# A change to a kernel

A Trainium2 kernel in raw Bass. Each change is traced through the code before it is run; then its result is given, and at the end why.

## The inputs

From the reference program:

~~~python
D_MODEL = 1024
BATCH = 1
SEQ = 512
DEPTH = 2
GRID_W = 64
CTX_LEN = 256
EPS = 1e-6
RET_HEADS = 8
RET_DV = D_MODEL // RET_HEADS
RET_DK = RET_DV // 2
RET_CHUNK = 128
ROPE_BASE = 10000.0
CONF_WIDTH = D_MODEL // 2
CONF_TAPS = 31
HY_WIDTH = D_MODEL // 2
HY_ORDER = 2
HY_SHORT_TAPS = 3
HY_BANDS = 16
HY_EMB = 2 * HY_BANDS + 1
HY_HIDDEN = 64
HY_DECAY_SHORT_PCT = 0.3
HY_DECAY_LONG_PCT = 1.5
HY_DECAY_TARGET = 1e-2
PEER_HEADS = 8
PEER_NKEYS = 128
PEER_EXPERTS = PEER_NKEYS * PEER_NKEYS
PEER_DKEY = D_MODEL // PEER_HEADS
PEER_TOPK = 16
PEER_TOKEN_BLOCK = 128
N_BRANCH = 3
OFF_Q = 0
OFF_K = OFF_Q + RET_HEADS * RET_DK
OFF_V = OFF_K + RET_HEADS * RET_DK
OFF_G = OFF_V + RET_HEADS * RET_DV
OFF_CONF = OFF_G + RET_HEADS * RET_DV
OFF_HY = OFF_CONF + 2 * CONF_WIDTH
OFF_GATE = OFF_HY + (HY_ORDER + 1) * HY_WIDTH
IN_COLS = OFF_GATE + N_BRANCH * D_MODEL
kernel_name = "hybrid_retention_conformer_hyena_peer_dit"
~~~

The reference program's inputs, by name, type and shape:

~~~text
x: float32 [1, 512, 1024]
c: float32 [1, 1024]
ctx: float32 [1, 256, 1024]
c_ctx: float32 [1024]
ada_w: float32 [2, 1024, 6144]
ada_b: float32 [2, 6144]
norm1_g: float32 [2, 1024]
norm2_g: float32 [2, 1024]
w_in: float32 [2, 1024, 8704]
ret_decay_logit: float32 [2, 2, 8]
ret_gn_g: float32 [2, 1024]
w_br_ret: float32 [2, 1024, 1024]
conf_dw_w: float32 [2, 31, 512]
conf_dw_b: float32 [2, 512]
conf_ln_g: float32 [2, 512]
conf_ln_b: float32 [2, 512]
w_br_conf: float32 [2, 512, 1024]
hy_short_w: float32 [2, 3, 1536]
hy_short_b: float32 [2, 1536]
hy_w1: float32 [2, 33, 64]
hy_b1: float32 [2, 64]
hy_freq: float32 [2, 64]
hy_w2: float32 [2, 64, 64]
hy_b2: float32 [2, 64]
hy_w3: float32 [2, 64, 2048]
hy_b3: float32 [2, 2048]
hy_bias: float32 [2, 2, 512]
w_br_hy: float32 [2, 512, 1024]
w_out: float32 [2, 1024, 1024]
peer_wq: float32 [2, 1024, 1024]
peer_keys: float32 [2, 8, 2, 128, 64]
peer_u: float32 [2, 16384, 1024]
peer_v: float32 [2, 16384, 1024]
final_g: float32 [1024]
~~~

## The kernel

This version passes the check below. Parts that the changes do not touch are left out, as marked.

~~~python
import math
from contextlib import ExitStack
import numpy as np
import concourse.bass as bass
from concourse import mybir
F32 = mybir.dt.float32
U32 = mybir.dt.uint32
F32R = mybir.dt.float32r
ALU = mybir.AluOpType
ACT = mybir.ActivationFunctionType
AX = mybir.AxisListType
ds = bass.ds
P = 128
D = 1024
KC = D // P
SEQ, CTX = 512, 256
# ... lines 17 to 19 left out
HEADS, DK, DV = 8, 64, 128
TAPS, HALF = 31, 15
# ... lines 22 to 25 left out
TOPK = 16
# ... lines 27 to 37 left out
        self.sem = stack.enter_context(nc.semaphore(name))
        self.base = 0
    def at(self, n):
        return n + self.base
    def add(self, n):
        self.base += n
def build(nc, xT, cT, ctxT, final_g, ada, mix, peer_u, peer_uv, peer_rows, peer_v, par, hw1, hw2, hw3, keys, k_mats, k_rope,
          k_dec, k_decc, k_feat_x, k_feat_c, k_win_x, k_win_c, k_dft_x, k_dft_c, out):
    stack = ExitStack()
    with stack:
        M0 = -(-(14208 + NPAR + 265) // 8) * 8
        kept = stack.enter_context(nc.sbuf_tensor("kept", [P, M0], F32))
        sb_at = nc.sbuf_base - 4 * M0
        arena = stack.enter_context(nc.sbuf_tensor("arena", [P, 53200 - M0], F32))
        ps = stack.enter_context(nc.psum_tensor("psum", [P, 8, 512], F32))
        spec_d = nc.dram_tensor("spec_scratch", (2, 2, P, 4 * 2 * 512), F32, kind="Internal").ap()
        gate_d = nc.dram_tensor("gate_scratch", (NK, P, SEQ), F32, kind="Internal").ap()
        ctx_rows_d = nc.dram_tensor("ctx_rows_scratch", (2, P, D), F32, kind="Internal").ap()
        ctx_ids_d = nc.dram_tensor("ctx_ids_scratch", (2, P, P), U32, kind="Internal").ap()
        ctx_gates_d = nc.dram_tensor("ctx_gates_scratch", (2, P, P), F32, kind="Internal").ap()
        def new(name):
            return Count(nc, stack, name)
        loaded = [new(f"weights_loaded_{k}") for k in range(4)]
        blocks_done = new("blocks_done")
        bank_free = new("bank_free")
        gate_ready = new("gate_ready")
        consts_in = new("consts_loaded")
        store_done = new("store_done")
        pe_a, pe_b = new("pe_first"), new("pe_second")
# ... lines 67 to 74 stand in the diff
        w_gated, w_rounded, w_ready = new("w_gated"), new("w_rounded"), new("w_split")
        rows_out, columns_done = new("ada_rows_out"), new("ada_columns_done")
        root_ready = new("root_ready")
        gates_in = [new("gates_loaded_0"), new("gates_loaded_1")]
        rows_in = [new(f"expert_rows_loaded_{k}") for k in range(6)]
        gate_stored = [new("gate_half_stored_0"), new("gate_half_stored_1")]
        weighted, equal_ready = new("weighted_hots_ready"), new("equal_hots_ready")
        pe_c, turned = new("pe_third"), new("picks_turned")
        rows_free, dots_ready, gelu_ready = new("expert_rows_free"), new("dots_ready"), new("small_gelu_ready")
        ctx_in, ctx_free, ctx_gelu = new("ctx_slots_loaded"), new("ctx_rows_free"), new("ctx_gelu_ready")
        ctx_rows_in = [new(f"ctx_rows_loaded_{k}") for k in range(6)]
        short_begun = new("short_filter_begun")
        spectrum_made, spectrum_read = new("spectrum_made"), new("spectrum_read")
        hyena_out, odd_out = new("hyena_channels_out"), new("odd_half_out")
        a_ready, a_free, o_done = new("hidden_ready"), new("hidden_read"), new("outputs_done")
        def flat(at, n):
            return kept[:, at:at + n] if at < M0 else arena[:, at - M0:at - M0 + n]
        def area(at, *shape):
            n = int(np.prod(shape))
            v = flat(at, n)
            if len(shape) == 2:
                v = v.rearrange("p (a b) -> p a b", b=shape[1])
            if len(shape) == 3:
                v = v.rearrange("p (a b c) -> p a b c", b=shape[1], c=shape[2])
            return v
        T_OF = {"X": SEQ, "C": CTX}
        res_flat = {"X": area(0, 4096), "C": area(4096, 2048)}
        res = {s: v.rearrange("p (a t) -> p a t", t=T_OF[s]) for s, v in res_flat.items()}
        ctx_k = area(6144, 4, 256)
        ctx_v = area(7168, 2, 1024)
        ring = area(9216, 4, 1024)
        mats = area(13312, 7, 128)
        ident, rotate, mean_d, mean_c, mean_h, ones, iota = (mats[:, n, :] for n in range(7))
# ... lines 108 to 113 left out
        lg = area(o + 160, 16)
        lt = area(o + 176, 5, 16)
        fin_g = area(o + 256, 8)
        eps = area(o + 264, 1)
        SEG = {"X": 0, "C": 1}
# ... lines 119 to 130 left out
        tables = {"ada": ada, "mix": mix}
# ... lines 132 to 135 left out
        def block_of(entry):
            kind, l, n = entry
# ... lines 138 to 140 left out
        def load_ahead(eng, n):
            at, j = place[0] + 4, 0
            ahead = order[at:at + n]
            while j < len(ahead):
                kind, l, first = ahead[j]
# ... lines 146 to 148 left out
                if kind != "peer" and whole > 4:
                    with eng.Fori(0, whole // 4) as i:
                        for k in range(4):
                            eng.wait_ge(blocks_done.sem, blocks_done.at(4 * i + (j + k + 1)))
                            eng.dma_start(ring[:, k, :], tables[kind][l, ds(4 * i + (first + k), 1)].rearrange("o p n -> p (o n)"))\
                               .then_inc(loaded[k].sem, 16)
                else:
                    for k in range(whole):
                        eng.wait_ge(blocks_done.sem, blocks_done.at(j + k + 1))
                        eng.dma_start(ring[:, k, :], block_of(ahead[j + k])).then_inc(loaded[k].sem, 16)
# ... lines 159 to 165 left out
        def pe_linear(pe, first, n, act, T):
            with pe.Fori(0, n // 4) as i:
                for k in range(4):
                    pe.wait_ge(loaded[k].sem, loaded[k].at(16 * i + (4 * first + 16)))
                    pe.wait_ge(bank_free.sem, bank_free.at(4 * i + (first + k + 1)))
# ... lines 171 to 197 left out
        def skewed(eng, n, prepare, finish, begun, more, unrolled=False):
# ... lines 199 to 229 left out
        def gather_ctx(pool, table, bufs, first, end, freed=0):
# ... lines 231 to 236 left out
        def ctx_dots(dve, bufs, first, end, start=0, turns=0):
# ... lines 238 to 278 left out
                sp.dma_start(res_flat["X"], xT).then_inc(consts_in.sem, 16)
# ... lines 280 to 397 left out
        def stage_filters(l, s):
# ... lines 399 to 413 left out
            sq = area(a + 11264, 4, 512)
# ... lines 415 to 424 left out
            with nc.Block() as block:
# ... lines 426 to 488 left out
                def _(dve):
# ... lines 490 to 522 left out
                    for o in range(2):
                        dve.wait_ge(root_ready.sem, root_ready.at(o + 1))
# ... lines 525 to 527 left out
                    for o in range(2):
                        for kt in range(ne):
                            for r in range(2):
                                dve.wait_ge(pe_a.sem, pe_a.at(2 + 4 * nt + j + 1))
                                even, odd = parts[:, j % 2, 0, :], parts[:, j % 2, 1, :]
                                dve.scalar_tensor_tensor(even, ps[:, 2 * (j % 2), :], 1.0 / L, inv[:, o, :], ALU.mult, ALU.mult)
                                dve.scalar_tensor_tensor(odd, ps[:, 2 * (j % 2) + 1, :], 1.0 / L, inv[:, o, :],
                                                         ALU.mult, ALU.mult).then_inc(dve_b.sem, 1)
                                dve.drain()
                                dve.tensor_tensor(stage(o, kt, 0, r), even, odd, ALU.add)
                                dve.tensor_tensor(stage(o, kt, 1, r), even, odd, ALU.subtract).then_inc(spectrum_made.sem, 1)
# ... lines 539 to 553 left out
        def stage_norm(s, norm, dst, rs):
            T = T_OF[s]
            with nc.Block() as block:
                @block.scalar
                def _(act):
                    for kc in range(KC):
                        act.activation(dst[:, kc, :], res[s][:, kc, :], ACT.Square).then_inc(act_a.sem, 1)
                    act.wait_ge(pe_a.sem, pe_a.at(1))
                    act.activation(rs, ps[:, 7, 0:T], ACT.Sqrt, bias=eps).then_inc(root_ready.sem, 1)
                    for kc in range(KC):
                        act.wait_ge(dve_a.sem, dve_a.at(kc + 1))
                        if norm < 2:
                            act.activation(dst[:, kc, :], dst[:, kc, :], ACT.Identity,
                                           scale=amp[:, 2 * norm + SEG[s], kc:kc + 1],
                                           bias=mod[:, 24 * norm + kc, SEG[s]:SEG[s] + 1])
# ... lines 569 to 571 left out
                def _(pe):
# ... lines 573 to 575 left out
                    last.then_inc(pe_a.sem, 1)
                @block.vector
                def _(dve):
                    dve.wait_ge(root_ready.sem, root_ready.at(1))
                    dve.reciprocal(rs, rs)
                    dve.drain()
                    for kc in range(KC):
                        dve.tensor_tensor(dst[:, kc, :], res[s][:, kc, :], rs, ALU.mult).then_inc(dve_a.sem, 1)
# ... lines 584 to 587 left out
        def places(s):
# ... lines 589 to 592 left out
            m["qk"] = area(b + 4096, 8 * T)
# ... lines 594 to 596 left out
            m["k_dft"] = k_dft_x if s == "X" else k_dft_c
# ... lines 598 to 603 left out
            m["ret"] = b + 18552
# ... lines 605 to 609 left out
                                 split_tensor("z_hi" + s, r + 4096, 4, T), split_tensor("z_lo" + s, b + 22648, 4, T))
            return m
        both = {s: places(s) for s in ("C", "X")}
        def stage_project(s, m, full, beside=False):
            T, nt = m["T"], m["nt"]
            n_qk = 8 if full else 4
            total = 44 if full else 12
            off = 0 if full else 4
# ... lines 618 to 623 stand in the diff
            EARLY = P - LATE
            dots_of = shares(24, 8) + shares(40, 8, 24) + shares(24, 8, 64) + shares(EARLY - 88, 8, 88) + shares(LATE, 12, EARLY)
            with nc.Block() as block:
                @block.sync
                def _(sp):
                    if beside:
                        sp.dma_start(ctx_id, ctx_ids_d[1]).then_inc(ctx_in.sem, 16)
                        sp.dma_start(ctx_h, ctx_rows_d[1]).then_inc(ctx_in.sem, 16)
                    load_ahead(sp, total)
                if beside:
                    @block.gpsimd
                    def _(pool):
                        pool.wait_ge(ctx_in.sem, ctx_in.at(32))
                        gather_ctx(pool, peer_rows, bufs, 0, EARLY)
                        pool.wait_ge(bank_free.sem, bank_free.at(32 + 4))
                        gather_ctx(pool, peer_rows, late, EARLY, P, EARLY)
                @block.tensor
                def _(pe):
                    pe.wait_ge(dve_a.sem, dve_a.at(1))
                    pe_split_linear(pe, hi2, 0, 0, n_qk, (u_hi, u_lo), T)
                    with pe.Fori(0, 2) as i:
                        for k in range(4):
                            pe.wait_ge(loaded[k].sem, loaded[k].at(16 * i + (4 * n_qk + 16)))
                            pe.wait_ge(bank_free.sem, bank_free.at(4 * i + (n_qk + k + 1)))
# ... lines 648 to 655 left out
                def _(act):
                    def rounder(first, n0):
                        return lambda j, k: act_round_block(act, hi2, j + first, n0, k)
                    def sigmoid(first):
                        def finish(i, k):
                            act.wait_ge(blocks_done.sem, blocks_done.at(4 * i + (first + k + 1)))
                            act.wait_ge(bank_free.sem, bank_free.at(4 * i + (first + k + 1)))
# ... lines 663 to 672 left out
                        skewed(act, 12, rounder(32, 24), nothing, True, False)
                @block.vector
                def _(dve):
                    def rest(n0):
                        return lambda j, k: dve_rest_block(dve, hi2, j + n0, k)
                    def keep_qk(i, k):
                        dve.wait_ge(blocks_done.sem, blocks_done.at(4 * i + (k + 1)))
# ... lines 680 to 687 stand in the diff
                           .then_inc(bank_free.sem, 1)
                    cp_flat = m["cp"].rearrange("p a b -> p (a b)")
                    cstep = T + 2 * HALF
                    def keep_glu(i, k):
                        if k % 2:
                            dve.wait_ge(gate_ready.sem, gate_ready.at(2 * i + (8 + (k + 1) // 2)))
                            dve.tensor_tensor(cp_flat[:, ds(2 * cstep * i + (k // 2) * cstep + HALF, T)],
                                              ps[:, k - 1, 0:T], tmp[:, k, :], ALU.mult).then_inc(bank_free.sem, 2)
                    hp_flat = m["hp"].rearrange("p a b -> p (a b)")
                    hstep = T + 2
                    def with_dots(keep, first):
                        def finish(i, k):
                            keep(i, k)
                            at, end = dots_of[first + 4 * i + k]
                            if first < 32:
                                ctx_dots(dve, bufs, at, end)
                            else:
                                ctx_dots(dve, late, at, end, EARLY, EARLY // len(bufs))
                        return finish if beside else keep
                    def keep_hp(i, k):
                        dve.wait_ge(blocks_done.sem, blocks_done.at(4 * i + (32 + k + 1)))
                        dve.tensor_copy(hp_flat[:, ds(4 * hstep * i + k * hstep + 1, T)], ps[:, k, 0:T]).then_inc(bank_free.sem, 1)
# ... lines 710 to 744 left out
        def stage_rope(m):
            a = m["rest"]
            cos, sin, t = area(a, 512), area(a + 512, 512), area(a + 1024, 2, 512)
            qk = m["qk"]
            with nc.Block() as block:
                @block.sync
                def _(sp):
                    sp.dma_start(cos, k_rope[0]).then_inc(consts_in.sem, 16)
                    sp.dma_start(sin, k_rope[1]).then_inc(consts_in.sem, 16)
                @block.tensor
                def _(pe):
                    for n in range(8):
                        if n >= 2:
                            pe.wait_ge(dve_a.sem, dve_a.at(n - 1))
                        pe.matmul(ps[:, n % 2, :], rotate, qk[:, n * 512:(n + 1) * 512], start=True, stop=True)\
                          .then_inc(pe_a.sem, 1)
                @block.vector
                def _(dve):
                    dve.wait_ge(consts_in.sem, consts_in.at(32))
                    for n in range(8):
                        x = qk[:, n * 512:(n + 1) * 512]
                        dve.wait_ge(pe_a.sem, pe_a.at(n + 1))
                        dve.tensor_tensor(t[:, n % 2, :], ps[:, n % 2, :], sin, ALU.mult).then_inc(dve_a.sem, 1)
                        dve.tensor_tensor(x, x, cos, ALU.mult)
                        dve.drain()
                        dve.tensor_tensor(x, x, t[:, n % 2, :], ALU.add)
            consts_in.add(32)
            pe_a.add(8)
# ... lines 773 to 812 stand in the diff
                    sp.dma_start(lag, k_dec).then_inc(consts_in.sem, 16)
# ... lines 814 to 951 stand in the diff
            hs = area(a, 12, T)
            tmp, sq, rs = area(a + 6144, 4, T), area(a + 8192, 4, T), area(a + 10240, T)
            sg = sq
            short_w, short_b = par_of("hsw"), par_of("hsb")
            g = m["g"].rearrange("p (a t) -> p a t", t=T)
            mg = m["merged"].rearrange("p a t -> p (a t)")
            hc = m["hc"]
            cp_flat = m["cp"].rearrange("p a b -> p (a b)")
            step = T + 2 * HALF
            w, b = par_of("cdw"), par_of("cdb")
            lng, lnb = par_of("clg"), par_of("clb")
            with nc.Block() as block:
                @block.sync
                def _(sp):
                    sp.dma_start(m["fwd"].rearrange("p a b c -> p (a b c)"), m["k_dft"][0]).then_inc(consts_in.sem, 16)
                    load_ahead(sp, 16)
                @block.tensor
                def _(pe):
                    def merge_block(i, k):
                        pe.wait_ge(loaded[k].sem, loaded[k].at(16 * i + 16))
                        pe.wait_ge(bank_free.sem, bank_free.at(4 * i + (k + 1)))
# ... lines 973 to 977 left out
                    def mean_of(bank, x):
                        for c in range(CT4):
                            last = pe.matmul(ps[:, bank, 0:T], mean_c, x[:, c, :], start=c == 0, stop=c == CT4 - 1)
                        last.then_inc(pe_a.sem, 1)
# ... lines 982 to 986 left out
                    pe.wait_ge(dve_a.sem, dve_a.at(1))
# ... lines 988 to 993 left out
                def _(act):
                    def gate(i, k):
                        act.wait_ge(blocks_done.sem, blocks_done.at(4 * i + (k + 1)))
                        act.wait_ge(bank_free.sem, bank_free.at(4 * i + (k + 1)))
                        act.activation(tmp[:, k, :], ps[:, k, 0:T], ACT.Sigmoid).then_inc(gate_ready.sem, 1)
                    for c in range(12):
                        last = act.activation(hs[:, c, :], m["hp"][:, c, 0:T], ACT.Identity, scale=short_w[:, c:c + 1],
                                              bias=short_b[:, c:c + 1])
# ... lines 1002 to 1006 left out
                    act.wait_ge(dve_a.sem, dve_a.at(2))
                    act.activation(sq, hc, ACT.Square).then_inc(act_a.sem, 1)
                    act.wait_ge(pe_a.sem, pe_a.at(2))
                    act.activation(rs, ps[:, 5, 0:T], ACT.Sqrt, bias=eps).then_inc(root_ready.sem, 1)
                    gate(3, 2)
                    act.wait_ge(dve_a.sem, dve_a.at(3))
                    act.activation(sg, hc, ACT.Sigmoid).then_inc(act_a.sem, 1)
                @block.vector
                def _(dve):
                    def merge(i, k):
                        dve.wait_ge(blocks_done.sem, blocks_done.at(4 * i + (k + 1)))
                        dve.wait_ge(gate_ready.sem, gate_ready.at(2 * i + (k + 1) // 2))
                        dve.tensor_tensor(mg[:, ds(2 * T * i + (k // 2) * T, T)], ps[:, k, 0:T], tmp[:, k - 1, :], ALU.mult)\
                           .then_inc(bank_free.sem, 2)
# ... lines 1021 to 1038 left out
                    dve.drain().then_inc(dve_a.sem, 1)
                    merge(3, 1)
                    dve.wait_ge(pe_a.sem, pe_a.at(1))
                    dve.tensor_tensor(hc, hc, ps[:, 4, 0:T].unsqueeze(1).broadcast_to([P, 4, T]), ALU.subtract).then_inc(dve_a.sem, 1)
                    dve.wait_ge(short_begun.sem, short_begun.at(1))
                    short_tap(1)
                    dve.wait_ge(root_ready.sem, root_ready.at(1))
# ... lines 1046 to 1065 left out
        def stage_hyena(s, m, beside=False):
# ... lines 1067 to 1079 left out
            bias = par_of("hbias")
# ... lines 1081 to 1275 left out
        def stage_merge_others(s, m, beside=False):
# ... lines 1277 to 1284 left out
            with nc.Block() as block:
# ... lines 1286 to 1293 left out
                def _(pe):
                    def merge_block(i, n):
                        k, c, kind = n % 4, n // 3, n % 3
# ... lines 1297 to 1320 left out
                def _(act):
                    def gate(i, n):
                        if n % 3 < 2:
                            c, kind = n // 3, n % 3
                            act.wait_ge(blocks_done.sem, blocks_done.at(12 * i + (n + 1)))
                            act.activation(tmp[:, 2 * (c % 2) + kind, :], ps[:, 2 * (c % 2) + kind, 0:T], ACT.Sigmoid)\
                               .then_inc(gate_ready.sem, 1)
# ... lines 1328 to 1399 left out
        def stage_out(s, m):
            T = T_OF[s]
            def add(dve, i, k):
                x = res_flat[s][:, ds(4 * T * i + k * T, T)]
                gate = mod_flat[:, ds(8 * i + (2 * (16 + k) + SEG[s]), 1)]
                return dve.scalar_tensor_tensor(x, ps[:, k, 0:T], gate, x, ALU.mult, ALU.add)
# ... lines 1406 to 1435 left out
        def stage_select(l, s, with_ada):
# ... lines 1437 to 1440 left out
            CHUNKS = 32
# ... lines 1442 to 1455 left out
            PAIRS = 7 * TOPK
# ... lines 1457 to 1468 left out
            with nc.Block() as block:
# ... lines 1470 to 1536 left out
                def _(act):
# ... lines 1538 to 1541 left out
                    def exponentials(n):
                        act.wait_ge(dve_c.sem, dve_c.at(n + 1))
                        act.activation(best, best, ACT.Exp).then_inc(act_a.sem, 1)
# ... lines 1545 to 1578 left out
                def _(dve):
                    def hots(t, first, end):
                        if t < 0 or t >= dense:
                            return
                        if t == dense - 1:
                            first, end = (min(CHUNKS, -(-3 * n // 2)) for n in (first, end))
# ... lines 1585 to 1698 left out
                        dve.tensor_scalar(row_id[0] if s == "X" else ctx_ids[t], row_f, float(l * NK * P), None, ALU.add)
# ... lines 1700 to 1728 left out
        rows = [area(M0 + 2048 * q, 2 * D) for q in range(6)]
# ... lines 1730 to 1774 left out
                        act.activation(h_hi[:, kc, :], ht["X"][:, kc, 0:TD], ACT.Copy).then_inc(act_a.sem, 1)
# ... lines 1776 to 1796 left out
                        dve.tensor_tensor(h_lo[:, kc, :], ht["X"][:, kc, 0:TD], h_hi[:, kc, :].bitcast(F32), ALU.subtract)
# ... lines 1798 to 1801 left out
        def stage_experts(l):
# ... lines 1803 to 1819 left out
            with nc.Block() as block:
                @block.sync
                def _(sp):
# ... lines 1823 to 1825 left out
                    def step(b, k):
                        if at_most(b, k, NK - 3):
                            load_u(b, k + 3)
                        if past(b, k, 1) and at_most(b, k, NK - 1):
                            sp.wait_ge(o_done.sem, o_done.at(b + k))
                            sp.dma_start(ring[:, 2 + (k + 1) % 2, :], peer_uv[ds((b + (l * NK + k + 1)) * P, P), D:2 * D])\
                              .then_inc(loaded[2 + (k + 1) % 2].sem, 16)
                        if k % 2 == 1 and at_most(b, k, NK - 4):
                            sp.wait_ge(w_ready.sem, w_ready.at(b + (k + 1)))
                            load_gates(b, k + 3)
# ... lines 1836 to 1860 left out
                def _(pe):
# ... lines 1862 to 1880 left out
                    def step(b, k):
                        if at_most(b, k, NK - 2):
                            hidden(b, k + 2)
                        outputs(b, k, isinstance(b, int) and b + k == NK - 1)
# ... lines 1885 to 1890 left out
                def _(act):
# ... lines 1892 to 1907 left out
                    def step(b, k):
                        if at_most(b, k, NK - 1):
                            round_w(b, k + 1)
                        if at_most(b, k, NK - 3):
                            round_u(b, k + 3)
                        act.wait_ge(dots_ready.sem, dots_ready.at(b + (k + 1)))
                        act.activation(slot_g[:, G * k:G * k + G], slot_a[:, G * k:G * k + G], ACT.Gelu_apprx_tanh)\
                           .then_inc(gelu_ready.sem, 1)
                        if at_most(b, k, NK - 2):
                            gelu(b, k + 2)
                        if at_most(b, k, NK - 1):
                            round_v(b, k + 1)
# ... lines 1920 to 1928 left out
                def _(dve):
# ... lines 1930 to 1967 left out
                    def step(b, k):
                        if at_most(b, k, NK - 1):
                            weigh(b, k + 1)
                        dots(b, k)
                        if at_most(b, k, NK - 1):
                            rest_w(b, k + 1)
                        if at_most(b, k, NK - 3):
                            rest_u(b, k + 3)
                        if at_most(b, k, NK - 1):
                            rest_v(b, k + 1)
                        add_rows(b, k)
# ... lines 1979 to 2077 left out
def _constants():
# ... lines 2079 to 2092 left out
    lag = np.arange(896)[None, :] - 384 - np.arange(P)[:, None]
    c, p = np.arange(640)[None, :], np.arange(P)[:, None]
    decc = np.stack([c - p + CTX - 128, SEQ + 128 - c + p], 1).astype(f)
    got = dict(mats=mats.reshape(P, -1), rope=rope, dec=lag.astype(f), decc=decc.reshape(P, -1))
    for s, L in (("x", SEQ), ("c", CTX)):
# ... lines 2098 to 2111 left out
        back = np.stack([tab[0::2], tab[1::2]]).transpose(3, 0, 2, 1)
# ... lines 2113 to 2115 left out
def kernel(x, c, ctx, c_ctx, ada_w, ada_b, norm1_g, norm2_g, w_in, ret_decay_logit, ret_gn_g, w_br_ret, conf_dw_w,
# ... lines 2117 to 2120 left out
    A = np.asarray
    x, c, ctx, c_ctx, w_in = A(x), A(c), A(ctx), A(c_ctx), A(w_in)
    mix, par, keys = [], [], []
    for l in range(DEPTH):
        wb = _blocks(w_in[l])
        ret, conf_hy = _blocks(w_br_ret[l]), _blocks(np.concatenate([A(w_br_conf[l]), A(w_br_hy[l])], 0))
        conf, hy, gate = wb[24:32], wb[32:44], wb[44:68]
# ... lines 2128 to 2174 left out
~~~

## The check

Each version is built for the chip and then run in the instruction-level simulator with its race detector on. The run must end, and the outputs must be finite and agree with the reference within bounds. A version can fail by a data race, a semaphore race, a deadlock, NaN or inf, wrong values, a read of memory that it has not written, or a refusal by the build. The simulator fills memory that was never written with NaN and refuses most reads of bytes that still belong to an earlier tile. The race detector takes semaphore waits and drains, with what follows from them, as order. Queue order serves between TensorE's matmuls and transposes, except in the row-tile case below; on another engine it does not order a compute instruction's write after an earlier compute instruction's read, whatever the distance. It also counts as data races, when nothing orders them, two engines on one PSUM bank and 32-partition quadrant, reads included; two matmuls from different row tiles of one tiling mode into one bank and quadrant; and two Pool instructions in which different Q7 cores both read or both write the same 16 partitions, the cores being counted from each operand's start partition. A wait on an engine's compute instruction covers its earlier compute instructions. Most reads of SBUF or PSUM bytes last written under another tensor's name are refused, padding included.

## Change 1, to the kernel above

~~~diff
--- before.py
+++ after.py
@@ -67,8 +67,10 @@
         dve_a, dve_b, dve_c = new("dve_first"), new("dve_second"), new("dve_third")
         act_a, act_b = new("act_first"), new("act_second")
         pool_a = new("pool_first")
-        exponents, staged = new("exponents_ready"), new("pair_staged")
-        mean_ready, var_ready, squared = new("mean_ready"), new("variance_ready"), new("squares_ready")
+        back_ready, exponents = new("backward_exponents_ready"), new("exponents_ready")
+        score_ready, prob_ready, value_done = new("scores_ready"), new("probabilities_ready"), new("values_weighed")
+        var_ready, squared, gated = new("variance_ready"), new("squares_ready"), new("heads_gated")
+        rs_ready, spread_ready, normed = new("inverse_roots_ready"), new("inverse_roots_spread"), new("heads_normed")
         u_hi, v_hi = new("u_rounded"), new("v_rounded")
         u_split, v_split = new("u_split"), new("v_split")
         block_hi, block_lo = new("block_rounded"), new("block_split")
@@ -618,6 +620,7 @@
             tmp = area(m["ret"], 4, T)
             qk, v, g = m["qk"], m["v"], m["g"]
             u_hi, u_lo, hi2 = m["project_split"]
+            head_sum = lt[:, 3:5, 0:nt]
             bufs = [area(M0 + 20600 + 1024 * k, D) for k in range(6)]
             late = [area(m["ret"] + 1024 * k, D) for k in range(2)]
             LATE = 14
@@ -680,8 +683,11 @@
                         dve.tensor_copy(qk[:, ds(4 * T * i + (off + k) * T, T)], ps[:, k, 0:T]).then_inc(bank_free.sem, 1)
                     def keep_v(i, k):
                         dve.wait_ge(blocks_done.sem, blocks_done.at(4 * i + (n_qk + k + 1)))
-                        dve.tensor_copy(v[:, :, ds(4 * P * i + k * P, P)],
-                                        ps[:, k, 0:T].rearrange("p (a b) -> p a b", b=P)).then_inc(bank_free.sem, 1)
+                        x = ps[:, k, 0:T].rearrange("p (a b) -> p a b", b=P)
+                        dve.tensor_reduce(head_sum[:, k % 2], x, AX.X, ALU.add)
+                        dve.drain()
+                        dve.scalar_tensor_tensor(v[:, :, ds(4 * P * i + k * P, P)], head_sum[:, k % 2].unsqueeze(2).broadcast_to([P, nt, P]),
+                                                 -1.0 / DV, x, ALU.mult, ALU.add).then_inc(bank_free.sem, 1)
                     def keep_g(i, k):
                         dve.wait_ge(gate_ready.sem, gate_ready.at(4 * i + (k + 1)))
                         dve.tensor_tensor(g[:, ds(4 * T * i + k * T, T)], ps[:, k, 0:T], tmp[:, k, :], ALU.mult)\
@@ -773,40 +779,36 @@
             dve_a.add(8)
         def stage_retention(s, m):
             T, nt = m["T"], m["nt"]
-            own = [("own", j) for j in range(nt)]
-            tiles = own + ([("ctx", j) for j in range(2)] if s == "X" else [])
+            tiles = [("own", j) for j in range(nt)] + ([("ctx", j) for j in range(2)] if s == "X" else [])
             NJ = len(tiles)
-            BANKS = (0, 1, 6)
+            PAIRS = HEADS // 2
+            SCORE, OUT, VAR, SPREAD = (0, 1, 2, 3), (4, 5), 6, 7
             a = m["rest"]
-            lag = area(a, 896)
-            a += 896
-            decc = area(a, 2, 640)
-            a += 1280
-            back = area(a, 896)
-            a += 896
-            ec = area(a, 2, 640)
-            a += 1280
-            tables = [area(a + 1536 * n, 896) for n in range(2)]
-            tables_c = [area(a + 1536 * n + 896, 640) for n in range(2)]
-            a += 3072
-            q_s, k_s = area(a, T), area(a + 512, T)
-            a += 1024
-            v_s = area(a, 6, 256)
-            a += 1536
-            prob = area(a, 3, 512)
-            o_s, o_c, rs = (area(m["ret"] + 512 * n, T) for n in range(3))
-            kc_s = area(m["ret"] + 1536, 256)
+            lag, decc = area(a, 896), area(a + 896, 2, 640)
+            a += 2176
+            tables = [[area(a + 1536 * (2 * n + h), 896) for h in range(2)] for n in range(2)]
+            tables_c = [[area(a + 1536 * (2 * n + h) + 896, 640) for h in range(2)] for n in range(2)]
+            a += 6144
+            prob = [[area(a + 512 * (2 * n + h), T) for h in range(2)] for n in range(2)]
+            a += 2048
+            back_c = [area(a + 640 * h, 640) for h in range(2)]
+            a = m["ret"]
+            sq = [area(a + 512 * h, T) for h in range(2)]
+            rs = area(a + 1024, T)
+            pick_row = area(a + 1536, 224)
+            back_rate = area(a + 1760, HEADS)
             qk, v, g = m["qk"], m["v"], m["g"]
             SC = DK ** -0.5
             gn = par_of("gn")
-            def over_heads(eng, step):
-                step(0, 0)
-                step(0, 1)
-                with eng.Fori(0, 2) as i:
-                    step(2 * i, 2)
-                    step(2 * i, 3)
-                step(0, 6)
-                step(0, 7)
+            if s == "X":
+                EXPONENTS, COMPLETE, ROOT = {1: (0, 1)}, {3: (0,), 4: (1,)}, (2, 5)
+                SPREADS, NORMS = {j: (j - 2,) for j in range(2, 6)}, {j: (j - 3,) for j in range(3, 6)}
+            else:
+                EXPONENTS, COMPLETE, ROOT = {0: (0, 1)}, {1: (0, 1)}, (3, 0)
+                SPREADS, NORMS = {1: (0, 1, 2, 3)}, {}
+            late_norms = [n for n in range(4) if not any(n in x for x in NORMS.values())]
+            def gated_of(head):
+                return g[:, T * head:T * head + T]
             with nc.Block() as block:
                 @block.sync
                 def _(sp):
@@ -814,138 +816,196 @@
                     sp.dma_start(decc.rearrange("p a b -> p (a b)"), k_decc).then_inc(consts_in.sem, 16)
                 @block.scalar
                 def _(act):
-                    def exponentials(x, c):
-                        act.wait_ge(exponents.sem, exponents.at(x + (c + 1)))
-                        table = tables[c % 2]
-                        last = act.activation(table, table, ACT.Exp)
+                    def backward(c, h):
+                        head = 2 * c + h
+                        if c >= 2:
+                            act.wait_ge(prob_ready.sem, prob_ready.at(2 * NJ * (c - 1)))
+                        act.activation(tables[c % 2][h], lag, ACT.Copy, scale=back_rate[:, head:head + 1])\
+                           .then_inc(back_ready.sem, 1)
+                    def exponentials(c, h):
+                        head = 2 * c + h
+                        act.wait_ge(exponents.sem, exponents.at(head + 1))
+                        last = act.activation(tables[c % 2][h], tables[c % 2][h], ACT.Exp)
                         if s == "X":
-                            for d in range(2):
-                                last = act.activation(ec[:, d, :], decc[:, d, :], ACT.Exp, scale=lg[:, ds(x + (8 * d + c), 1)])
+                            act.activation(tables_c[c % 2][h], decc[:, 0, :], ACT.Exp, scale=lg[:, head:head + 1])
+                            last = act.activation(back_c[h], decc[:, 1, :], ACT.Exp, scale=lg[:, 8 + head:9 + head])
                         last.then_inc(act_a.sem, 1)
-                    def square(x, c):
-                        act.wait_ge(dve_b.sem, dve_b.at(x + (c + 1)))
-                        act.activation(o_s, o_c, ACT.Square).then_inc(squared.sem, 1)
-                    def root(x, c):
-                        act.wait_ge(var_ready.sem, var_ready.at(x + (c + 1)))
-                        act.activation(rs, ps[:, 4, 0:T], ACT.Sqrt, bias=eps).then_inc(root_ready.sem, 1)
-                    def step(x, c):
+                    def square(c, h):
+                        act.wait_ge(value_done.sem, value_done.at(2 * NJ * c + 2 * NJ))
+                        if h == 1:
+                            act.wait_ge(gated.sem, gated.at(2 * c + 1))
                         if c > 0:
-                            square(x, c - 1)
-                        if c < 7:
-                            exponentials(x, c + 1)
+                            act.wait_ge(var_ready.sem, var_ready.at(2 * c))
+                        act.activation(sq[h], ps[:, OUT[h], 0:T], ACT.Square).then_inc(squared.sem, 1)
+                    def root(n):
+                        act.wait_ge(var_ready.sem, var_ready.at(4 * n + 4))
+                        if n > 0:
+                            act.wait_ge(spread_ready.sem, spread_ready.at(4 * n))
+                        act.activation(rs, ps[:, VAR, 0:T], ACT.Sqrt, bias=eps).then_inc(root_ready.sem, 1)
+                    act.wait_ge(consts_in.sem, consts_in.at(32))
+                    act.wait_ge(dve_a.sem, dve_a.at(1))
+                    for h in range(2):
+                        backward(0, h)
+                    for h in range(2):
+                        exponentials(0, h)
+                    for c in range(PAIRS):
+                        if c + 1 < PAIRS:
+                            for h in range(2):
+                                backward(c + 1, h)
                         if c > 0:
-                            root(x, c - 1)
-                        act.wait_ge(pe_b.sem, pe_b.at(x + (c + 1)))
-                        act.activation(o_s, ps[:, 2 + 3 * (c % 2), 0:T], ACT.Copy).then_inc(act_b.sem, 1)
-                    act.wait_ge(consts_in.sem, consts_in.at(32))
-                    exponentials(0, 0)
-                    over_heads(act, step)
-                    square(0, 7)
-                    root(0, 7)
+                            for h in range(2):
+                                square(c - 1, h)
+                        if c + 1 < PAIRS:
+                            for h in range(2):
+                                exponentials(c + 1, h)
+                        if c == 2:
+                            root(0)
+                    for h in range(2):
+                        square(PAIRS - 1, h)
+                    root(1)
                 @block.tensor
                 def _(pe):
-                    def mean(x, c):
-                        pe.wait_ge(act_b.sem, act_b.at(x + (c + 1)))
-                        pe.matmul(ps[:, 3, 0:T], mean_h, o_s, start=True, stop=True).then_inc(mean_ready.sem, 1)
-                    def variance(x, c):
-                        pe.wait_ge(squared.sem, squared.at(x + (c + 1)))
-                        pe.matmul(ps[:, 4, 0:T], mean_h, o_s, start=True, stop=True).then_inc(var_ready.sem, 1)
-                    def step(x, c):
-                        h = c % 2
-                        b = h * DK
-                        if h == 0:
-                            pe.wait_ge(staged.sem, staged.at(x + (c + 1)))
-                        def score(j):
-                            kind, jt = tiles[j]
-                            k = k_s if kind == "own" else kc_s
-                            pe.matmul(ps[:, BANKS[j % 3], 0:T], k[b:b + DK, jt * P:(jt + 1) * P], q_s[b:b + DK, :],
-                                      start=True, stop=True).then_inc(pe_a.sem, 1)
-                        score(0)
-                        score(1)
-                        for j in range(NJ):
-                            if j + 2 < NJ:
-                                score(j + 2)
-                            if c > 0 and j == 0:
-                                mean(x, c - 1)
-                            if c > 0 and j == min(2, NJ - 1):
-                                variance(x, c - 1)
-                            pe.wait_ge(dve_c.sem, dve_c.at(NJ * x + (NJ * c + j + 1)))
-                            last = pe.matmul(ps[:, 2 + 3 * h, 0:T], v_s[:, j, h * P:(h + 1) * P], prob[:, j % 3, 0:T],
-                                             start=j == 0, stop=j == NJ - 1)
-                        last.then_inc(pe_b.sem, 1)
-                    over_heads(pe, step)
-                    mean(0, 7)
-                    variance(0, 7)
+                    def score(i):
+                        c, j = divmod(i, NJ)
+                        kind, jt = tiles[j]
+                        if i >= 2:
+                            pe.wait_ge(prob_ready.sem, prob_ready.at(2 * i - 2))
+                        for h in range(2):
+                            rows = slice(DK * h, DK * h + DK)
+                            if kind == "own":
+                                k = qk[rows, (4 + c) * T + jt * P:(4 + c) * T + jt * P + P]
+                            else:
+                                k = ctx_k[rows, c, jt * P:jt * P + P]
+                            pe.matmul(ps[:, SCORE[2 * (i % 2) + h], 0:T], k, qk[rows, c * T:c * T + T], start=True, stop=True)\
+                              .then_inc(score_ready.sem, 1)
+                    def values(i):
+                        c, j = divmod(i, NJ)
+                        kind, jt = tiles[j]
+                        x = v if kind == "own" else ctx_v
+                        if j == 0 and c > 0:
+                            pe.wait_ge(squared.sem, squared.at(2 * c))
+                            pe.wait_ge(gated.sem, gated.at(2 * c))
+                        for h in range(2):
+                            head = 2 * c + h
+                            pe.wait_ge(prob_ready.sem, prob_ready.at(2 * i + h + 1))
+                            pe.matmul(ps[:, OUT[h], 0:T], x[:, jt, head * P:head * P + P], prob[i % 2][h],
+                                      start=j == 0, stop=j == NJ - 1).then_inc(value_done.sem, 1)
+                    def variance(c):
+                        if c == 2:
+                            pe.wait_ge(root_ready.sem, root_ready.at(1))
+                        for h in range(2):
+                            row = 2 * (c % 2) + h
+                            pe.wait_ge(squared.sem, squared.at(2 * c + h + 1))
+                            pe.matmul(ps[:, VAR, 0:T], pick_row[:, 96 - 32 * row:224 - 32 * row], sq[h],
+                                      start=row == 0, stop=row == 3).then_inc(var_ready.sem, 1)
+                    def spread(n, row):
+                        pe.wait_ge(rs_ready.sem, rs_ready.at(n + 1))
+                        if n == 0 and row > 0:
+                            pe.wait_ge(normed.sem, normed.at(row))
+                        if n == 1 and row != 1:
+                            pe.wait_ge(normed.sem, normed.at(max(4, 2 + row + 1)))
+                        bank = VAR if n == 1 and row % 2 else SPREAD
+                        pe.matmul(ps[:, bank, 0:T], ones[32 * row:32 * row + 1, :], rs[32 * row:32 * row + 1, :],
+                                  start=True, stop=True).then_inc(spread_ready.sem, 1)
+                    score(0)
+                    score(1)
+                    for i in range(PAIRS * NJ):
+                        c, j = divmod(i, NJ)
+                        if i + 2 < PAIRS * NJ:
+                            score(i + 2)
+                        values(i)
+                        if c > 0 and j == 1:
+                            variance(c - 1)
+                        if c == 3:
+                            for row in SPREADS.get(j, ()):
+                                spread(0, row)
+                    variance(PAIRS - 1)
+                    for row in range(4):
+                        spread(1, row)
                 @block.vector
                 def _(dve):
-                    def stage_pair(x, c):
-                        if c > 0:
-                            dve.wait_ge(pe_b.sem, pe_b.at(x + c))
-                        at = (T // 2) * x + T * (c // 2)
-                        at_v = 128 * x + 128 * c
-                        dve.tensor_copy(q_s, qk[:, ds(at, T)])
-                        dve.tensor_copy(k_s, qk[:, ds(at + 4 * T, T)])
-                        last = dve.tensor_copy(v_s[:, 0:nt, :], v[:, :, ds(at_v, 256)])
-                        if s == "X":
-                            dve.tensor_copy(kc_s, ctx_k.rearrange("p a b -> p (a b)")[:, ds(at_v, 256)])
-                            last = dve.tensor_copy(v_s[:, nt:nt + 2, :], ctx_v[:, :, ds(at_v, 256)])
-                        last.then_inc(staged.sem, 2)
-                    def centre(x, c):
-                        dve.wait_ge(mean_ready.sem, mean_ready.at(x + (c + 1)))
-                        dve.tensor_tensor(o_c, o_s, ps[:, 3, 0:T], ALU.subtract).then_inc(dve_b.sem, 1)
-                    def end(x, c):
-                        dve.wait_ge(root_ready.sem, root_ready.at(x + (c + 1)))
-                        dve.reciprocal(rs, rs)
-                        dve.drain()
-                        dve.tensor_tensor(o_c, o_c, rs, ALU.mult)
-                        dve.drain()
-                        gh = g[:, ds(T * x + T * c, T)]
-                        dve.scalar_tensor_tensor(gh, o_c, gn[:, ds(x + c, 1)], gh, ALU.mult, ALU.mult)
-                        dve.drain()
-                    def make_exponents(x, c):
-                        dve.tensor_scalar(back, lag, lg[:, ds(x + (8 + c), 1)], -1.0, ALU.mult, ALU.mult)
-                        dve.drain()
-                        dve.scalar_tensor_tensor(tables[c % 2], lag, lg[:, ds(x + c, 1)], back, ALU.mult, ALU.min)\
-                           .then_inc(exponents.sem, 1)
-                    def complete(x, c):
-                        dve.wait_ge(act_a.sem, act_a.at(x + (c + 1)))
-                        diagonal = tables[c % 2][:, 384:512]
+                    def make_exponents(c, h):
+                        head = 2 * c + h
+                        dve.wait_ge(back_ready.sem, back_ready.at(head + 1))
+                        table = tables[c % 2][h]
+                        dve.scalar_tensor_tensor(table, lag, lg[:, head:head + 1], table, ALU.mult, ALU.min).then_inc(exponents.sem, 1)
+                    def complete(c, h):
+                        dve.wait_ge(act_a.sem, act_a.at(2 * c + h + 1))
+                        diagonal = tables[c % 2][h][:, 384:512]
                         dve.tensor_tensor(diagonal, diagonal, ident, ALU.add)
                         if s == "X":
-                            dve.tensor_tensor(tables_c[c % 2], ec[:, 0, :], ec[:, 1, :], ALU.add)
-                        dve.drain()
-                    def step(x, c):
-                        if c % 2 == 0:
-                            stage_pair(x, c)
-                        table, table_c = tables[c % 2], tables_c[c % 2]
-                        for j, (kind, jt) in enumerate(tiles):
-                            dve.wait_ge(pe_a.sem, pe_a.at(NJ * x + (NJ * c + j + 1)))
+                            x = tables_c[c % 2][h]
+                            dve.tensor_tensor(x, x, back_c[h], ALU.add)
+                        dve.drain()
+                    def probabilities(i):
+                        c, j = divmod(i, NJ)
+                        kind, jt = tiles[j]
+                        for h in range(2):
                             if kind == "own":
-                                w = table[:, 384 - 128 * jt:384 - 128 * jt + T]
+                                decay = tables[c % 2][h][:, 384 - 128 * jt:384 - 128 * jt + T]
                             else:
-                                w = table_c[:, 128 - 128 * jt:128 - 128 * jt + T]
-                            dve.scalar_tensor_tensor(prob[:, j % 3, 0:T], ps[:, BANKS[j % 3], 0:T], SC, w, ALU.mult, ALU.mult)\
-                               .then_inc(dve_c.sem, 1)
-                            if c > 1 and j == 1:
-                                end(x, c - 2)
-                            if c > 0 and j == 1:
-                                centre(x, c - 1)
-                            if c < 7 and j == min(2, NJ - 1):
-                                make_exponents(x, c + 1)
-                        if c < 7:
-                            complete(x, c + 1)
+                                decay = tables_c[c % 2][h][:, 128 - 128 * jt:128 - 128 * jt + T]
+                            dve.wait_ge(score_ready.sem, score_ready.at(2 * i + h + 1))
+                            if i >= 2:
+                                dve.wait_ge(value_done.sem, value_done.at(2 * i - 3 + h))
+                            dve.scalar_tensor_tensor(prob[i % 2][h], ps[:, SCORE[2 * (i % 2) + h], 0:T], SC, decay, ALU.mult, ALU.mult)\
+                               .then_inc(prob_ready.sem, 1)
+                    def gate(c):
+                        for h in (1, 0):
+                            head = 2 * c + h
+                            dve.wait_ge(value_done.sem, value_done.at(2 * NJ * c + 2 * NJ))
+                            if h == 0:
+                                dve.wait_ge(squared.sem, squared.at(2 * c + 1))
+                            x = gated_of(head)
+                            dve.scalar_tensor_tensor(x, ps[:, OUT[h], 0:T], gn[:, head:head + 1], x, ALU.mult, ALU.mult)\
+                               .then_inc(gated.sem, 1)
+                    def invert(n):
+                        dve.wait_ge(root_ready.sem, root_ready.at(n + 1))
+                        dve.reciprocal(rs, rs).then_inc(rs_ready.sem, 1)
+                    def normalize(n, row):
+                        dve.wait_ge(spread_ready.sem, spread_ready.at(4 * n + row + 1))
+                        x = gated_of(4 * n + row)
+                        bank = VAR if n == 1 and row % 2 else SPREAD
+                        dve.tensor_tensor(x, x, ps[:, bank, 0:T], ALU.mult).then_inc(normed.sem, 1)
+                    dve.memset(pick_row, 0.0)
+                    dve.tensor_scalar(back_rate, lg[:, 8:16], -1.0, None, ALU.mult)
+                    dve.drain()
+                    dve.memset(pick_row[:, 96:97], 1.0 / DV).then_inc(dve_a.sem, 1)
                     dve.wait_ge(consts_in.sem, consts_in.at(32))
-                    make_exponents(0, 0)
-                    complete(0, 0)
-                    over_heads(dve, step)
-                    end(0, 6)
-                    centre(0, 7)
-                    end(0, 7)
+                    for h in range(2):
+                        make_exponents(0, h)
+                    for h in range(2):
+                        complete(0, h)
+                    for i in range(PAIRS * NJ):
+                        c, j = divmod(i, NJ)
+                        probabilities(i)
+                        if c > 0 and j == 0:
+                            gate(c - 1)
+                        if c + 1 < PAIRS:
+                            for h in EXPONENTS.get(j, ()):
+                                make_exponents(c + 1, h)
+                            for h in COMPLETE.get(j, ()):
+                                complete(c + 1, h)
+                        if (c, j) == ROOT:
+                            invert(0)
+                        if c == 3:
+                            for row in NORMS.get(j, ()):
+                                normalize(0, row)
+                    gate(PAIRS - 1)
+                    dve.drain()
+                    for row in late_norms:
+                        normalize(0, row)
+                    invert(1)
+                    for row in range(4):
+                        normalize(1, row)
             consts_in.add(32)
-            for c in (act_a, act_b, root_ready, pe_b, dve_b, mean_ready, var_ready, squared, exponents, staged):
+            dve_a.add(1)
+            for c in (back_ready, exponents, act_a, squared, gated, var_ready, spread_ready, normed):
                 c.add(HEADS)
-            pe_a.add(8 * NJ)
-            dve_c.add(8 * NJ)
+            for c in (score_ready, prob_ready, value_done):
+                c.add(HEADS * NJ)
+            root_ready.add(2)
+            rs_ready.add(2)
         def stage_conformer(s, m):
             T = m["T"]
             a = m["rest"]
~~~

### Trace

1. The hunks in diff order.
- Semaphores: `staged` and `mean_ready` go; `back_ready`, `score_ready`, `prob_ready`, `value_done`, `gated`, `rs_ready`, `spread_ready` and `normed` come.
- `stage_project`: `head_sum = lt[:, 3:5, 0:nt]`.
- `keep_v`: reduce, drain, then a subtraction fused into the move to `v`.
- `stage_retention` setup: heads in pairs; scores in banks 0-3, outputs 4-5, variance 6, spread 7; new areas over `m["rest"]` and `m["ret"]`.
- Act, PE and DVE programs rewritten, and the counter advances with them.

2. Semaphore count: eight come and two go, net +6. The printed list is well under 256. No printed line outside the diff uses the removed names.

3. `keep_v` arithmetic: does centring early give the same function? The output is the sum of prob times v, so subtracting each token's mean over a head's 128 channels commutes with it. Block k is one head: `v[:, :, ds(4 * P * i + k * P, P)]`, DV = 128. The result is `-1/DV * sum + x`. `ctx_v` must be centred too; its filling is left out, and `keep_v` is the only printed writer of v for either stream.

4. `keep_v` order: reduce(0) writes slot 0, drain, stt(0) reads slot 0; reduce(1), drain, stt(1); reduce(2) writes slot 0. The drain of k=1 follows stt(0), so the write is ordered after the read. From k=3 to the next trip's k=0 the slots go 1 then 0, and the drain at k=3 covers stt(2). The stt has one PSUM input, as VectorE requires. `lt` is five rows of 16, ending at o+256 where `fin_g` begins. Other uses of `lt` are left out.

5. Space. Old `rest`: 896+1280+896+1280+3072+1024+1536+1536 = 11520 words. New: 2176+6144+2048+1280 = 11648, which is 128 words more. The start of `rest` and NPAR are left out, so the total cannot be formed; this remains a small risk. `ret`: 1760+8 = 1768, below the old 1792.

6. Variance placement: `pick_row[:, 96 - 32*row:224 - 32*row]` puts column 96 at slice index 32*row. Row 3 gives 0:128, row 0 gives 96:224, both inside 224. Head 4n+row therefore lands on partition 32*row and the rest receive zero; sqrt(0+eps) is finite. Start is at row 0 and stop at row 3. Between variance(0) and variance(1) nothing else writes bank 6, so the open group survives.

7. Initial writes: `pick_row` memset and `back_rate`, drain, then the column memset with `dve_a`. Act waits `dve_a.at(1)`, which covers `back_rate`. PE reaches `pick_row` through `squared`, whose act instructions follow that wait. `ACT.Copy` takes a [P,1] pointer scale; the Trainium skill allows pointer scales on ACTIVATE and names no exception for Copy.

8. Tables: backward(c') for c'>=2 waits `prob_ready` 2*NJ*(c'-1), which means pairs 0..c'-2 are finished. backward(2) waits 12 in X, so tables[0] is free. `back_c[h]` is rewritten by exponentials(c+1,h) after `exponents`, which DVE signals after complete(c)'s drain. complete(c+1) drains before the next pair reads. The signs match the old code: lag times -lg[8+head], then min.

9. Scores: score(i) waits `prob_ready` 2i-2, both halves of i-2 read. The h=0 and h=1 matmuls come from row tiles 0 and 64, in different banks. A bank sees the same row tile each time. Operands: q at c*T, k at (4+c)*T, ctx_k at pair c, all matching the old offsets.

10. Probabilities(i) wait `value_done` 2i-3+h. values(i-2,h) makes the count 2(i-2)+h+1 = 2i-3+h, which is exact.

11. Output banks: could act and DVE meet? Act square(c,0) reads bank 4 while gate reads head h=1 in bank 5. The gate on bank 4 waits `squared` 2c+1, and square(c,1) on bank 5 waits `gated` 2c+1. PE's next pair waits `squared` 2c and `gated` 2c, so the banks never meet. `sq[h]` is rewritten only after `var_ready` 2c.

12. X deadlock walk. i=6: score(8) needs prob 14, so probabilities(6), which precedes gate(0) on DVE. values(6) then needs gate(0), which needs square(0). Act has passed backward(2), needing prob 12. At c=2, exponentials(3) needs make_exponents at (2,1); root(0) needs `var_ready` 4 from variance(1) at (2,1); invert(0) comes at (2,5). At c=3, PE spread(0,0) is at j=2, normalize(0,0) at j=3, spread(0,1) at j=3 waiting `normed` 1. Probabilities(21) needs only score 21 and values(19), both issued. The last trip, spread(0,3), waits `normed` 3, given at (3,5). It runs on.

13. C walk, NJ=2. At (3,0) DVE does gate(2) before invert(0); gate needs square(2), after root(0) on act, which needs variance(1) at i=5. That is available. After values(7), variance(2) and spread(0,0), spread(0,1) waits normalize(0,0) after gate(3). gate(3) needs value_done 16 and square(3,0), whose `var_ready` 6 comes from variance(2), issued earlier. No cycle.

14. Ends: root(1) waits `var_ready` 8 and `spread_ready` 4, so rs is no longer read. variance(2) waits `root_ready` 1 before restarting bank 6. spread(1,0) waits normed 4; spread(1,1) uses bank 6, after `rs_ready` 2 proves root(1) read it. spread(1,2) waits 5 and spread(1,3) waits 6, so different row tiles never overlap in one bank: the previous matmul there was read first. Row starts 0/32/64/96 with K=1 are legal.

15. Same-engine reads after writes of g: gate(1) is at (2,0), with complete's drains before pair 3. For heads 6 and 7 the drain after `gate(PAIRS - 1)` stands. invert's result goes to PE through `rs_ready`.

16. Counter advances: eight for each per-head counter; HEADS*NJ for scores, probabilities and values; 2 for roots and inversions; 1 for `dve_a`. Increments agree: 4 pairs times 2 heads times NJ, and two calls each of root and invert.

17. Weighing: no fault follows from the printed lines. The riskiest new access is the reuse of bank 6 by spread(1,1), closed by `pe.wait_ge(rs_ready.sem, rs_ready.at(n + 1))`. What remains open is 128 more words in `rest`, the other uses of `lt`, and the filling of `ctx_v`. The forecast is a pass.

Verdict before the run: it passes the check (chance of passing: 80 in 100).

### Result

The version passed the check. It also gave the right result on a Trainium2 chip.

## Why change 1 passed

A near version failed with a data race:

~~~text
RaceCondition: Single-core race (core 0)
WRITE(kept) without proper synchronization with prior op READ(kept) which is DVE instruction #193, but this WRITE is only synchronized with DVE instructions through #192.
Prior Instruction I-1759 : DVE TensorScalarPtr out=[dt.float32@arena_set:R[DVE_tmp_1757][[38440, 128], [1024, 2], [1, 128]]] in=[dt.float32@kept_set+14731:[[14760, 128], [1, 2], [0, 128]], -0.0078125, dt.float32@psum_set:[[4096, 128], [1, 256]]] op0=AluOpType.mult reverse0=False op1=AluOpType.add reverse1=False apply_transpose=False is_tensor_scalar_addr=False is_scalar_tensor_tensor=True is_tensor_tensor_scan=False negate_second_output=False  update:S[bank_free]++1
[cut]
~~~

From that version to this one:

~~~diff
--- before.py
+++ after.py
@@ -621,5 +621,5 @@
             qk, v, g = m["qk"], m["v"], m["g"]
             u_hi, u_lo, hi2 = m["project_split"]
-            head_sum = lt[:, 4, 0:nt]
+            head_sum = lt[:, 3:5, 0:nt]
             bufs = [area(M0 + 20600 + 1024 * k, D) for k in range(6)]
             late = [area(m["ret"] + 1024 * k, D) for k in range(2)]
@@ -685,7 +685,7 @@
                         dve.wait_ge(blocks_done.sem, blocks_done.at(4 * i + (n_qk + k + 1)))
                         x = ps[:, k, 0:T].rearrange("p (a b) -> p a b", b=P)
-                        dve.tensor_reduce(head_sum, x, AX.X, ALU.add)
-                        dve.drain()
-                        dve.scalar_tensor_tensor(v[:, :, ds(4 * P * i + k * P, P)], head_sum.unsqueeze(2).broadcast_to([P, nt, P]),
+                        dve.tensor_reduce(head_sum[:, k % 2], x, AX.X, ALU.add)
+                        dve.drain()
+                        dve.scalar_tensor_tensor(v[:, :, ds(4 * P * i + k * P, P)], head_sum[:, k % 2].unsqueeze(2).broadcast_to([P, nt, P]),
                                                  -1.0 / DV, x, ALU.mult, ALU.add).then_inc(bank_free.sem, 1)
                     def keep_g(i, k):
~~~

In `keep_v` the place that could most easily break is the small `head_sum` buffer. Each call has VectorE reduce into it, drain, then read it as the broadcast operand of `scalar_tensor_tensor`. The next call's reduce writes again with nothing between it and that read.

The deciding rule is the check's: queue order on VectorE does not put a write after an earlier read, while drains do. The near version held one slot, `head_sum = lt[:, 4, 0:nt]`. Its message names the read of `kept`, I-1759, with the scale -0.0078125 (-1/128) and a `[0, 128]` broadcast, in a context-stream block (`[1, 256]`). It says the write is ordered only through #192, not #193. The writer is likely the next block's `tensor_reduce`; the message shown does not name it.

Here `head_sum[:, k % 2]` alternates two slots. The reduce of block 2 rewrites slot 0, and block 1's `dve.drain()` stands between it and block 0's read. The same holds across the loop edge, since block 3 uses slot 1 and the next trip's block 0 uses slot 0. The drain within a call also orders the reduce's write before its own read. Whether the one-slot form would go wrong on a chip is not run.

The trace in hindsight. The forecast was right. Step 4 decided it: it followed slots 0, 1, 0 and closed the reuse by block 1's drain, the very hazard of the near version, although the last step ranked bank 6 as riskier. Steps 3, 4 and 5 left `ctx_v`'s filling, other uses of `lt` and the start of `rest` to unprinted lines. Step 7 took the pointer scale on `ACT.Copy` from a page's silence. The pass settles these doubts for the check, and the correct chip run supports the result there.

To carry over. When a small scratch is added to a repeated VectorE step, look for a drain or wait between the last read of each slot and its next write, loop edge included. A drain that sits only between write and read protects a second slot's reuse, not a single slot's.
